# A change to a kernel

A Trainium2 kernel in raw Bass. Each change is traced through the code before it is run; then its result is given, and at the end why.

## The inputs

From the reference program:

~~~python
D_MODEL = 1024
BATCH = 1
SEQ = 256
DEPTH = 1
D_MIX = D_MODEL
D_CONV = D_MIX // 2
CONV_GROUPS = 8
D_GLA = D_MIX - D_CONV
GLA_HEADS = 4
HEAD_V = D_GLA // GLA_HEADS
HEAD_K = HEAD_V // 2
D_GLA_K = GLA_HEADS * HEAD_K
GATE_RANK = 16
GATE_NORMALIZER = 16.0
CHUNK = 64
D_FF = 2816
CONV_WIDTH = 3
EPS = 1e-6
SPLIT_SIZES = (D_CONV, D_CONV, D_CONV,
               D_GLA_K, D_GLA_K, D_GLA, D_GLA,
               GATE_RANK, GATE_RANK)
D_IN = sum(SPLIT_SIZES)
DEPTH_2 = 2
HEAD_DIM = 64
N_HEADS_TOTAL = D_MODEL // HEAD_DIM
N_HEADS_FOX = N_HEADS_TOTAL // 2
N_HEADS_SB = N_HEADS_TOTAL - N_HEADS_FOX
N_HEADS_SWA = N_HEADS_TOTAL
N_KV_SWA = max(1, N_HEADS_SWA // 8)
WINDOW = 128
Q_BLOCK = 128
ROPE_THETA = 500000.0
ROPE_DIM = HEAD_DIM // 4
D_FF_2 = ((8 * D_MODEL // 3 + 127) // 128) * 128
N_EXPERTS = 8
TOP_K = 2
D_FF_EXPERT = 7 * D_MODEL // 2
D_PLE = 256
LN_EPS = 1e-5
N_EVEN = (DEPTH_2 + 1) // 2
N_ODD = DEPTH_2 // 2
DEEPNORM_ALPHA = (2.0 * DEPTH_2) ** 0.25
def setup_inputs(seed=0):
    out = dict(first_inputs(seed))
    for name, value in second_inputs(seed + 1).items():
        if name != "x":
            out[name + "_2"] = value
    return out
def setup_inputs(seed=0):
    import zlib
    import numpy as np
    out = dict(_drawn_inputs(seed))
    spreads = {}
    factors = {'gate_bias_fwd': 3.655, 'gate_bias_bwd': 3.135, 'c_sinks_2': 7.821, 'router_b_2': 6.476}
    for name, (base, spread) in spreads.items():
        noise = np.random.default_rng([zlib.crc32(name.encode()), seed]).standard_normal(out[name].shape)
        drawn = base * np.exp(spread * noise) if base else spread * noise
        out[name] = jnp.asarray(drawn.astype(out[name].dtype))
    for name, factor in factors.items():
        out[name] = (out[name] * factor).astype(out[name].dtype)
    return out
~~~

## The kernel

This version passes the check below. Parts that the changes do not touch are left out, as marked.

~~~python
from contextlib import ExitStack
import concourse.bass as bass
from concourse import mybir
ALU = mybir.AluOpType
ACT = mybir.ActivationFunctionType
F32 = mybir.dt.float32
F32R = mybir.dt.float32r
I32 = mybir.dt.int32
BF16 = mybir.dt.bfloat16
U32 = mybir.dt.uint32
AX_X = mybir.AxisListType.X
P = 128
SEQ, D = 256, 1024
NT = SEQ // P
KD = D // P
NB = 512
# ... lines 17 to 19 left out
GLA_HEADS, HEAD_K, HEAD_V, GLA_CHUNK, RANK = 4, 64, 128, 64, 16
N_GK = GLA_HEADS * HEAD_K
C_GB, C_GC, C_GV, C_Q, C_K, C_V, C_GO, C_LR = 0, 512, 1024, 1536, 1792, 2048, 2560, 3072
# ... lines 23 to 48 left out
def weight_plan(w):
    def wide(m, k, n0, n):
        step = min(k, CHUNK // n) if n < NB else CHUNK // NB
        return (n0, n, [(k0, min(step, k - k0), m) for k0 in range(0, k, step)])
    def project(m, k, n):
        return [wide(m, k, n0, min(NB, n - n0)) for n0 in range(0, n, NB)]
    def gated(m):
        out = []
        for n0 in range(0, D_FF, NB):
            n = min(NB, D_FF - n0)
            out += [wide(m, KD, n0, n), wide(m, KD, D_FF + n0, n)]
        return out
    def ple(i):
        return [wide(w["ple_proj"][i], D_PLE // P, n0, NB) for n0 in range(0, D, NB)] + \
            [wide(w["ple_gate"][i], KD, n0, NB) for n0 in range(0, D, NB)]
# ... lines 64 to 73 left out
MOE_PAIRS = D_EXP // NB
# ... lines 75 to 77 left out
def build(nc, a, out, upto="end"):
# ... lines 79 to 98 left out
    LOOPS = {"w_in": (3, 2 * NB), "w_up": (5, NB), "ffn_up": (5, NB)}
    with ExitStack() as ctx:
# ... lines 101 to 135 left out
        busy = ones_tri[:].bitcast(BF16)
# ... lines 137 to 142 left out
        head_gain = sb("head_gain", [P, HEAD_V])
# ... lines 144 to 153 left out
        (p0, logd, tmp0, cum, e1, e2, e3, qk0, conv_w, gate_w, dec, ss8) = layout(
            at_phase, ("p0", [P, NT, D_IN], F32), ("logd", [P, NT, NB], F32), ("tmp0", [P, NT, NB], F32),
# ... lines 156 to 159 left out
        (kout, st, lrt) = layout(
            o_logd, ("kout", [P, NT, NB], F32),
            ("st", [P, 2, 2, 2 * NT, P], F32),
            ("lrt", [2 * RANK + 1, SEQ], F32))
        (state, q_half) = layout(
            at_xt, ("state", [P, 4, 4, HEAD_V], F32), ("q_half", [P, 2, 4, SEQ], F32))
# ... lines 166 to 185 left out
        (busy_first,) = layout(at_phase, ("busy_first", [P, NB], BF16))
        (sig, p_out) = layout(at_phase, ("sig", [P, 2, NT, NB], F32), ("p_out", [P, NT, D], F32))
        (xn_hi, xn_lo, xg_hi, xg_lo, mh_hi, mh_lo, mg, mh, rw, rw_hi, rw_lo) = layout(
            at_phase, ("xn_hi", [P, NT, D], F32R), ("xn_lo", [P, NT, D], F32R), ("xg_hi", [P, KD, P], F32R),
            ("xg_lo", [P, KD, P], F32R), ("mh_hi", [P, KE, P], F32R), ("mh_lo", [P, KE, P], F32R),
            ("mg", [P, NB], F32), ("mh", [P, 2, NB], F32), ("rw", [P, KD, N_EXP], F32), ("rw_hi", [P, KD, N_EXP], F32R),
# ... lines 192 to 196 left out
        psum = ctx.enter_context(nc.psum_tensor("psum", [P, 8, NB], F32))
        acc = [[psum[:, 2 * s + t, :] for t in range(NT)] for s in range(2)]
        scr = psum[:, 4:8, :]
        def sb_bank(g, u):
            return psum[:, 4 + 2 * (g % SB_SETS) + u, :]
        def sb_banks(g):
            b_ = 4 + 2 * (g % SB_SETS)
            return psum[:, b_:b_ + 2, 0:SCW]
        def acc_t(s, c_):
            return psum[:, 2 * s + c_ // 2, (c_ % 2) * SEQ:(c_ % 2 + 1) * SEQ]
        def acc_tall(s, nc_):
            return psum[:, 2 * s:2 * s + -(-nc_ // 2), :].rearrange("p b (f n) -> p (b f) n", n=SEQ)
        N_BEFORE_MOE = chunk0.get("moe", N_STATIC)
        R_ITEM = MOE_CHUNKS // RING
        def item_width(k):
            down = MOE_UP_CHUNKS <= k < MOE_CHUNKS
            return NB * MOE_DOWN[(k - MOE_UP_CHUNKS) % len(MOE_DOWN)] if down else CHUNK
# ... lines 214 to 245 left out
        def _(sp):
# ... lines 247 to 261 left out
            if "moe" in live:
                def expert(e, r):
                    k = N_BEFORE_MOE
                    for j in range(MOE_PAIRS):
                        for n0 in (j * NB, D_EXP + j * NB):
                            for k0 in (0, 4):
                                load(k, r, moe_up[bass.ds(e, 1), k0 * P:(k0 + 4) * P, n0:n0 + NB]
                                     .rearrange("e (k p) n -> p (e k) n", p=P), 4, NB)
                                k += 1
                    for n0 in (0, NB):
                        k0 = 0
                        for nk in MOE_DOWN:
                            load(k, r, moe_down[bass.ds(e, 1), k0 * P:(k0 + nk) * P, n0:n0 + NB]
                                 .rearrange("e (k p) n -> p (e k) n", p=P), nk, NB)
# ... lines 276 to 287 left out
            for q in range(2):
                sp.wait_ge(S("ple_added"), 3 + q)
                sp.dma_start(out[0, :, q * NB:(q + 1) * NB].rearrange("(t p) n -> p t n", p=P), x[:, :, q * NB:(q + 1) * NB])\
# ... lines 291 to 300 left out
        def _(pool):
# ... lines 302 to 320 left out
            pool.dma_start(head_gain[:], a["gla_head_norm"].broadcast_to([P, HEAD_V])).then_inc(S("head_gain_landed"), 16)
# ... lines 322 to 344 left out
            gc, gv = p0[:, :, C_GC:C_GC + D_HALF], p0[:, :, C_GV:C_GV + D_HALF]
# ... lines 346 to 359 left out
            pool.tensor_tensor(ya, ya, p0[:, :, C_GB:C_GB + D_HALF], ALU.mult).then_inc(S("ya_ready"), 1)
# ... lines 361 to 407 left out
        def _(act):
# ... lines 409 to 444 left out
            def squares(name):
                for bb, cc, n0, n, ps in phase[name]:
                    round_to(cc + len(ps) + 2)
                    wait_used(act, cc + len(ps))
                    for t in range(NT):
                        col = 8 + NT * (n0 // NB) + t
# ... lines 451 to 463 left out
            evacuate("w_lr", p0)
# ... lines 465 to 469 left out
            evacuate("w_in", p0)
# ... lines 471 to 487 left out
            go = p0[:, :, C_GO:C_GO + D_HALF]
# ... lines 489 to 491 left out
            copy(e2[:], psum[:, 0:4, 0:SEQ], ACT.Square).then_inc(S("o_sq"), 1)
# ... lines 493 to 497 left out
            def up_conv(blocks, r):
                (bg, cg, n0, n, _), (bv, cv, _, _, _) = blocks
                j, nc_ = n0 // NB, n // P
# ... lines 501 to 529 left out
            def softmax(q, probs, smx_):
                act.wait_ge(S("at_negm"), q + 1)
                for h in range(8):
                    for t, (c0, c1) in enumerate(((0, P), (P, SCW))):
                        i = copy(probs[:, h, c0:c1], probs[:, h, c0:c1], ACT.Exp, bias=smx_[:, 1, t, h:h + 1],
# ... lines 535 to 562 left out
            def fox_probs(half):
                act.wait_ge(S("fox_negm"), half + 1)
                for h in range(4 * half, 4 * half + 4):
                    for t, (c0, c1) in enumerate(((0, P), (P, SCW))):
                        copy(s_all[:, h, c0:c1], s_all[:, h, c0:c1], ACT.Exp, bias=smx[:, 1, t, h:h + 1],
# ... lines 568 to 603 left out
            def up_gated(blocks, r):
                (bg, cg, n0, n, _), (bv, cv, _, _, _) = blocks
                j, nc_ = n0 // NB, n // P
# ... lines 607 to 670 left out
            def item(i):
                c0, r = N_BEFORE_MOE, i * R_ITEM
                for j in range(MOE_PAIRS):
                    wait_used(act, c0 + 4 * j + 2, r)
                    if j:
                        act.wait_ge(S("mh_ready"), MOE_PAIRS * i + j)
                    copy(mg[:], psum[:, 2 * (j % 2), :], ACT.Silu).then_inc(S("mg_ready"), 1)
                    rounds(4 * j + 4, 4 * j + 6, r)
                    if j:
                        act.wait_ge(S("mh_t"), MOE_PAIRS * i + j)
                        copy(mh_hi[:, 4 * j - 4:4 * j, :], psum[:, 6 + (j - 1) % 2, :].rearrange("p (k n) -> p k n", n=P))\
# ... lines 682 to 685 left out
                copy(mh_hi[:, 4 * j - 4:4 * j, :], psum[:, 6 + (j - 1) % 2, :].rearrange("p (k n) -> p k n", n=P))\
                    .then_inc(S("mh_hi_ready"), 1)
                k = 4 * j + 4
                for n in range(2):
# ... lines 690 to 692 left out
                    wait_used(act, c0 + end, r)
                    copy(ys_hi[:, n * NB:(n + 1) * NB], psum[:, 4 + n, :], scale=gslot[:, 0:1])\
# ... lines 695 to 720 left out
        def _(dve):
# ... lines 722 to 772 left out
            def add_half(h, part):
                cols = slice(h * NB, (h + 1) * NB)
# ... lines 775 to 779 left out
            def follow_add(name):
                for bb, cc, n0, n, ps in phase[name]:
                    round_to(cc + len(ps) + 2)
                    wait_used(dve, cc + len(ps))
                    add_half(n0 // NB, lambda t: acc[bb % 2][t])
# ... lines 785 to 814 left out
            cum_ps = psum[:, 2:4, :].rearrange("p b (f n) -> p (b f) n", n=SEQ)
# ... lines 816 to 833 left out
            dve.memset(st[:], 0.0)
            dve.drain()
            for d, tri in ((0, tri_fwd), (1, tri_bwd)):
                dve.wait_ge(S("gla_scores"), d + 1)
                dve.copy_predicated(st[:, d].rearrange("p a b n -> p (a b) n"),
                                    tri[:].bitcast(I32).unsqueeze(1).broadcast_to([P, 8, P]),
                                    psum[:, 2 * d:2 * d + 2, :].rearrange("p b (k n) -> p (b k) n", n=P))\
# ... lines 841 to 855 left out
            for t in range(NT):
                go = p0[:, t, C_GO:C_GO + D_HALF].rearrange("p (b n) -> p b n", n=HEAD_V)
                TT(go, go, head_gain[:].unsqueeze(1).broadcast_to([P, GLA_HEADS, HEAD_V]), ALU.mult)
            dve.wait_ge(S("o_sq"), 1)
            dve.reduce_sum(ss8[:, 2, :], e2[:].rearrange("p a (b n) -> p (a b) n", n=HEAD_V), AX_X)
            dve.drain()
            TS(ss8[:, 0, :], ss8[:, 2, :], 1.0 / HEAD_V, RMS_EPS, ALU.mult, ALU.add).then_inc(S("o_ms"), 1)
# ... lines 863 to 865 left out
            o8 = e3[:].rearrange("p a (b n) -> p (a b) n", n=HEAD_V)
            for t in range(NT):
                TT(o8[:, 4 * t:4 * t + 4, :].rearrange("p (a b) n -> p a b n", b=2),
                   psum[:, 2 * t:2 * t + 2, 0:SEQ].rearrange("p a (b n) -> p a b n", n=HEAD_V),
                   ss8[:, 2, 4 * t:4 * t + 4].rearrange("p (a b) -> p a b", b=2).unsqueeze(3).broadcast_to([P, 2, 2, HEAD_V]),
# ... lines 871 to 873 left out
            for t in range(NT):
                heads = lambda v: v.rearrange("p (b a n) -> p a b n", a=2, n=HEAD_V)
                TT(heads(y[:, t, D_HALF:D]), o8[:, 4 * t:4 * t + 4, :].rearrange("p (a b) n -> p a b n", b=2),
                   heads(p0[:, t, C_GO:C_GO + D_HALF]), ALU.mult)
# ... lines 878 to 881 left out
            def up_conv(blocks, r):
                (bg, cg, n0, n, _), (bv, cv, _, _, _) = blocks
                j, nc_ = n0 // NB, n // P
# ... lines 885 to 906 left out
            if "w_up" in live:
                rms_before(2, 2)
                dve.wait_ge(S("cw_turned"), 1)
                dve.tensor_copy(cw[:].rearrange("p j k -> p (j k)"), psum[:, 0, 0:3 * 2 * KF]).then_inc(S("cw_ready"), 1)
# ... lines 911 to 929 left out
            def turned_probs(q):
                for h in range(8):
                    dve.wait_ge(S("at_t"), 8 * q + h + 1)
                    dve.tensor_copy(pt2[:, h % 2, :], psum[:, h % 2, 0:SCW]).then_inc(S("at_pt"), 1)
            def attended(q, smx_, column):
# ... lines 935 to 940 left out
                for t in range(NT):
                    i = TT(y[:, t, column:column + 8 * DH].rearrange("p (h n) -> p h n", n=DH),
                           psum[:, 2 + t, :].rearrange("p (h n) -> p h n", n=DH),
# ... lines 944 to 961 left out
            def fox_scores(half):
                hs = slice(4 * half, 4 * half + 4)
                for h in range(4 * half, 4 * half + 4):
                    dve.wait_ge(S("fox_qk"), h + 1)
                    for t, (c0, c1) in enumerate(((0, P), (P, SCW))):
                        i = STT(s_all[:, h, c0:c1], scr[:, h % 4, c0:c1], cq[:, t, h:h + 1], mask_fox[:, c0:c1],
# ... lines 968 to 1038 left out
            def up_gated(blocks, r):
                (bg, cg, n0, n, _), (bv, cv, _, _, _) = blocks
                j, nc_ = n0 // NB, n // P
# ... lines 1042 to 1117 left out
            def take_item(n):
                dve.wait_ge(S("gathered"), 3 * n + 2)
                dve.tensor_copy(xg_lo[:], psum[:, 2:4, :].rearrange("p b (k n) -> p (b k) n", n=P)).then_inc(S("xg_ready"), 1)
            def item(i):
                c0, r = N_BEFORE_MOE, i * R_ITEM
                for j in range(MOE_PAIRS):
# ... lines 1124 to 1127 left out
                    wait_used(dve, c0 + 4 * j + 4, r)
                    if j >= 2:
                        dve.wait_ge(S("mh_t"), MOE_PAIRS * i + j - 1)
                    TT(mh[:, j % 2, :], mg[:], psum[:, 2 * (j % 2) + 1, :], ALU.mult).then_inc(S("mh_ready"), 1)
# ... lines 1132 to 1137 left out
                for n in range(2):
# ... lines 1139 to 1142 left out
                    o = slice(n * NB, (n + 1) * NB)
                    STT(ys_lo[:, o], psum[:, 4 + n, :], gslot[:, 0:1], ys_hi[:, o].bitcast(F32), ALU.mult, ALU.subtract)\
                        .then_inc(S("ys_ready"), 1)
                take_item(i + 1)
                for t in range(NT):
                    dve.wait_ge(S("scattered"), 2 * i + t + 1)
                    TT(y[:, t, :], y[:, t, :], psum[:, 4 * t:4 * t + 2, :].rearrange("p b n -> p (b n)"), ALU.add)\
# ... lines 1150 to 1152 left out
            def lo_h(i, j):
                dve.wait_ge(S("mh_hi_ready"), MOE_PAIRS * i + j + 1)
                TT(mh_lo[:, 4 * j:4 * j + 4, :], psum[:, 6 + j % 2, :].rearrange("p (k n) -> p k n", n=P),
# ... lines 1156 to 1165 left out
            if "moe" in live:
# ... lines 1167 to 1233 left out
                    dve.reduce_sum(eidf[:, k:k + 1], tmp8, AX_X)
                    for src, dst in ((rank1, sc), (comb, cc_)):
                        TT(hot1, src, pick.unsqueeze(1).broadcast_to([P, NT, N_EXP]), ALU.mult)
                        dve.drain()
                        dve.reduce_sum(dst[:, :, N_EXP + k], hot1, AX_X)
                        dve.drain()
                    TS(sc[:, :, N_EXP + k], sc[:, :, N_EXP + k], -1.0 - P, None, ALU.add)
                    dve.drain()
                dve.tensor_copy(route_i[:, 0:3], eidf[:, 0:3])
                dve.drain().then_inc(S("routed"), 1)
                n_items = dve.value_load(route_i[0:1, 3:4], min_val=N_EXP, max_val=ITEMS)
                with dve.Fori(0, ITEMS) as i:
                    with dve.If(i < n_items):
                        item(i)
                    dve.end_ifs()
                me.cap = N_STATIC
                for t in range(NT):
                    for h in range(2):
                        dve.bn_stats(bn[:, t, h, :], y[:, t, h * NB:(h + 1) * NB])
                layer_norm(7, 10, y)
            if "ple1" in live:
                r = n_items * R_ITEM
                me.chunk += RING
                ple(1, 10, r)
        @block.tensor
        def _(pe):
            pe.sem_inc(S("w_used"), RING)
            mm = pe.matmul
            def rows_chunk(bl, i, hi, lo, rc=0, between=None):
                bb, cc, n0, n, ps = bl
                k0, nk, _ = ps[i]
                kmax = ps[-1][0] + ps[-1][1] - 1
                slot = (cc + i) % RING
                pe.wait_ge(S("lo_ready"), RING + cc + i + 1 + RING * rc)
                for kk in range(nk):
                    k = k0 + kk
                    wh = w_hi[:, slot, kk * n:(kk + 1) * n]
                    wl = w_lo[:, slot, kk * n:(kk + 1) * n]
                    for t in range(NT):
                        o = acc[bb % 2][t][:, 0:n]
                        mm(o, hi(k, t), wh, start=(k == 0), stop=False)
                        mm(o, hi(k, t), wl, start=False, stop=False)
                        m = mm(o, lo(k, t), wh, start=False, stop=(k == kmax))
                    if between:
                        between(k)
                m.then_inc(S("w_used"), 1)
            def wait_acc(bb, r=0):
                pe.wait_ge(S(f"acc_free{bb % 2}"), bb // 2 + 1 + r)
            def products(bl, r, hi, lo, r4=None, used=None):
                ra = 0 if r4 is not None else r
                rc = r if r4 is None else r4
                wait_acc(bl[0], ra)
                for i, (k0, _, _) in enumerate(bl[4]):
                    if used:
                        used(k0)
                    rows_chunk(bl, i, hi, lo, rc)
            def cols_chunk(bl, i, r=0):
                bb, cc, n0, n, ps = bl
                k0, nk, _ = ps[i]
                slot = (cc + i) % RING
                pe.wait_ge(S("lo_ready"), RING + cc + i + 1 + RING * r)
                for kk in range(nk):
                    k = k0 + kk
                    for c_ in range(-(-n // P)):
                        w_ = min(P, n - c_ * P)
                        cols = slice(kk * n + c_ * P, kk * n + c_ * P + w_)
                        o = acc_t(bb % 2, c_)[0:w_, :]
                        mm(o, w_hi[:, slot, cols], xt_hi[:, k, :], start=(k == 0 and c_ % 2 == 0), stop=False,
                           skip_group_check=True)
                        mm(o, w_hi[:, slot, cols], xt_lo[:, k, :], start=False, stop=False, skip_group_check=True)
                        m = mm(o, w_lo[:, slot, cols], xt_hi[:, k, :], start=False, stop=(k == KD - 1),
                               skip_group_check=True)
                m.then_inc(S("w_used"), 1)
            def products_t(bl, r):
                wait_acc(bl[0], r)
                for i in range(len(bl[4])):
                    cols_chunk(bl, i, r)
            xh = lambda k, t: xt_hi[:, k, t * P:(t + 1) * P]
            xl = lambda k, t: xt_lo[:, k, t * P:(t + 1) * P]
            hh = lambda k, t: ht_hi[:, k, t * P:(t + 1) * P]
# ... lines 1314 to 1322 stand in the diff
                    pe.wait_ge(S("busy_ready"), 1)
                    keep_warm(BEFORE[m], 7, busy_first)
                    pe.wait_ge(S("ident_ready"), 1)
                else:
                    if m == 1:
                        pe.wait_ge(S("tri_ready"), 1)
                    keep_warm(BEFORE[m])
                for t in range(NT):
                    if t and m:
                        keep_warm(4)
                    pe.wait_ge(S("t_source"), NT * m + t + 1)
                    for g in range(2):
                        for k in range(4):
                            i = turn(scr[:, 2 * t + g, k * P:(k + 1) * P], src[:, t, (4 * g + k) * P:(4 * g + k + 1) * P])
                        i.then_inc(S("t_ready"), 1)
                if m not in (0, 6, 10):
                    keep_warm(7, 3)
                pe.wait_ge(S("xt_ready"), 4 * (m + 1))
            def project(name, hi, lo, used=None):
                split_loop(pe, name, lambda blocks, r: [products(b_, r, hi, lo, used=used) for b_ in blocks])
            operand(0, y)
            project("w_lr", xh, xl)
            wait_phase_evacuated(pe, "w_lr")
            for t in range(NT):
                i = turn(scr[0:2 * RANK, 0, t * P:(t + 1) * P], p0[:, t, C_LR:C_LR + 2 * RANK])
            i.then_inc(S("lr_t"), 1)
            pe.wait_ge(S("lrt_ready"), 1)
            pe.wait_ge(S("lrt_ones"), 1)
            pe.wait_ge(S("gate_w_landed"), 64)
            for t in range(NT):
                i = mm(scr[:, 2 + t, :], lrt[:, t * P:(t + 1) * P], gate_w[:], start=True, stop=True)
            i.then_inc(S("gate_pre"), 1)
            project("w_in", xh, xl)
            wait_phase_evacuated(pe, "w_in")
            pe.wait_ge(S("logd_ready"), 1)
            pe.wait_ge(S("tri_ready"), 1)
            for g in range(4):
                for t in range(NT):
                    o = (g % 2) * SEQ + t * P
                    i = mm(psum[:, 2 + g // 2, o:o + P], logd[:, t, g * P:(g + 1) * P], (tri_fwd if g < 2 else tri_bwd)[:],
                           start=True, stop=True)
            i.then_inc(S("cum_t"), 1)
            for f in range(4):
                for t in range(NT):
# ... lines 1367 to 1372 stand in the diff
                for h in range(GLA_HEADS):
                    lane = slice(HEAD_K * (h % 2), HEAD_K * (h % 2 + 1))
                    for t in range(NT):
                        o = ((h // 2) * NT + t) * P
                        i = mm(psum[:, 2 * d + h % 2, o:o + P], e2[lane, 2 * d + h // 2, t * P:(t + 1) * P],
                               e1[lane, 2 * d + h // 2, t * P:(t + 1) * P], start=True, stop=True)
                i.then_inc(S("gla_scores"), 1)
            pe.wait_ge(S("k_out"), 1)
            for t in range(NT):
# ... lines 1382 to 1387 stand in the diff
                    lane = slice(GLA_CHUNK * (c_ % 2), GLA_CHUNK * (c_ % 2 + 1))
                    for hp in range(2):
                        h = 2 * (g % 2) + hp
                        i = mm(kv_place(g, c_)[HEAD_K * hp:HEAD_K * (hp + 1), :],
# ... lines 1392 to 1397 stand in the diff
            for t in range(NT):
                for h in range(GLA_HEADS):
                    o = psum[:, 2 * t + h % 2, (h // 2) * HEAD_V:(h // 2 + 1) * HEAD_V]
                    v = p0[:, t, C_V + h * HEAD_V:C_V + (h + 1) * HEAD_V]
                    lane = slice(HEAD_K * (h % 2), HEAD_K * (h % 2 + 1))
                    parts = [(st[:, d, h % 2, (h // 2) * NT + t, :], v) for d in range(2)]
                    for c_ in (2 * t, 2 * t + 1):
                        for d in range(2):
                            if c_ != (0 if d == 0 else 3):
                                g = 2 * d + h // 2
                                parts.append((q_half[lane, c_ % 2, g, t * P:(t + 1) * P], state[lane, g, c_, :]))
                    for k, (l, r_) in enumerate(parts):
                        i = mm(o, l, r_, start=(k == 0), stop=(k == len(parts) - 1))
                i.then_inc(S("gla_o"), 1)
            operand(1, y)
            project("w_out", xh, xl)
            def up(blocks, r):
                for b_ in blocks:
                    products_t(b_, r)
            if "w_up" in live:
                pe.wait_ge(S("cw_landed"), 16)
                wait_phase_evacuated(pe, "w_out")
                for j in range(3):
                    i = pe.transpose(psum[:, 0, j * 2 * KF:(j + 1) * 2 * KF], cw_rows[:, j, :], ident[0:2 * KF, 0:2 * KF])
                i.then_inc(S("cw_turned"), 1)
                operand(2, y)
# ... lines 1424 to 1429 stand in the diff
                    if q or h >= 4:
                        pe.wait_ge(S("at_s"), 8 * q + h - 3 if h >= 4 else 8 * q)
                    b_ = scr[:, h % 4, :]
                    for t, (c0, c1) in enumerate(((0, P), (P, SCW))):
                        i = mm(b_[:, c0:c1], queries(h)[:, t * P:(t + 1) * P], keys(h)[:, 0:c1 - c0], start=True, stop=True)
                    i.then_inc(S("at_qk"), 1)
            def attend(q, probs, values, pt_):
                def pv(h):
                    pe.wait_ge(S("at_pt"), 8 * q + h + 1)
                    if q and h == 0:
                        pe.wait_ge(S("at_y"), q)
                    o = slice(h * DH, (h + 1) * DH)
                    mm(psum[:, 2, o], pt_[:, h % 2, 0:P], values(h, 0), start=True, stop=True)
                    mm(psum[:, 3, o], pt_[:, h % 2, P:SEQ], values(h, 0), start=True, stop=False)
                    return mm(psum[:, 3, o], pt_[:, h % 2, SEQ:SCW], values(h, 1), start=False, stop=True)
                for h in range(8):
                    pe.wait_ge(S("at_p"), 8 * q + h + 1)
                    if 8 * q + h >= 2:
                        pe.wait_ge(S("at_pt"), 8 * q + h - 1)
                    for k in range(3):
                        i = turn(psum[:, h % 2, k * P:(k + 1) * P], probs[:, h, k * P:(k + 1) * P])
                    i.then_inc(S("at_t"), 1)
                    if h:
                        pv(h - 1)
                pv(7).then_inc(S("at_o"), 1)
            if "ab_in" in live:
                ks_b, qs_b, vs_b, fa_b, ka_b, qa_b, va_b = phase["ab_in"]
                head = lambda m, h: m[DH * (h % 2):DH * (h % 2 + 1), h // 2, :]
                def breaks(g):
                    if g >= SB_SETS:
                        pe.wait_ge(S("sb_taken"), g - SB_SETS + 1)
                    for u in range(2):
                        h = 2 * g + u
                        mm(sb_bank(g, u)[:, 0:SEQ], head(ks_t, h)[:, 0:P], head(qs_t, h), start=True, stop=True)
                        i = mm(sb_bank(g, u)[:, SEQ:SCW], head(ks_t, h)[:, P:SEQ], head(qs_t, h)[:, P:SEQ], start=False, stop=True,
                               skip_group_check=True)
                    i.then_inc(S("sb_z"), 1)
                def exponents(g):
                    pe.wait_ge(S("sb_sp"), g + 1)
                    for u in range(2):
                        o = sb_bank(g, u)
                        s0, s1 = stick[:, g % SB_SETS, u, 0:SEQ], stick[:, g % SB_SETS, u, SEQ:SCW]
                        mm(o[:, P:SEQ], neg_ones[:], s1, start=False, stop=False, skip_group_check=True)
                        mm(o[:, 0:SEQ], neg_from[:], s0, start=False, stop=False, skip_group_check=True)
                        i = mm(o[:, SEQ:SCW], neg_from[:], s1, start=False, stop=True, skip_group_check=True)
                    i.then_inc(S("sb_exponent"), 1)
                def weigh(g):
                    pe.wait_ge(S("sb_a"), g + 1)
                    for u in range(2):
                        h = 2 * g + u
                        v = lambda t: vs[:, t, h * DH:(h + 1) * DH]
                        o = lambda t: sb_bank(g, 0)[:, t * P + u * DH:t * P + (u + 1) * DH]
                        a_ = stick[:, g % SB_SETS, u, :]
                        mm(o(0), a_[:, 0:P], v(0), start=True, stop=True)
                        mm(o(1), a_[:, P:SEQ], v(0), start=True, stop=False)
                        i = mm(o(1), a_[:, SEQ:SCW], v(1), start=False, stop=True)
                    i.then_inc(S("sb_o"), 1)
                def fox_qk(h):
                    if h < 4:
                        pe.wait_ge(S("sb_taken"), 3 + h // 2)
                    else:
                        pe.wait_ge(S("fox_s"), h - 3)
                    b_ = scr[:, h % 4, :]
                    for t, (c0, c1) in enumerate(((0, P), (P, SCW))):
                        mm(b_[:, c0:c1], head(qa_t, h)[:, t * P:(t + 1) * P], head(ka_t, h)[:, 0:c1 - c0], start=(t == 0), stop=False,
                           skip_group_check=True)
                    mm(b_[:, 0:SCW], neg_head[0:N_AB, h, :], gate_hi[:], start=False, stop=False, skip_group_check=True)
                    mm(b_[:, 0:SCW], neg_head[0:N_AB, h, :], gate_lo[:], start=False, stop=True, skip_group_check=True)\
                        .then_inc(S("fox_qk"), 1)
                def fox_turn(h):
                    pe.wait_ge(S("fox_p"), h + 1)
                    if h >= 2:
                        pe.wait_ge(S("fox_pt"), h - 1)
                    for k in range(3):
                        i = turn(acc[va_b[0] % 2][h % 2][:, k * P:(k + 1) * P], s_all[:, h, k * P:(k + 1) * P])
                    i.then_inc(S("fox_t"), 1)
                def fox_pv(h):
                    pe.wait_ge(S("fox_pt"), h + 1)
                    o = slice(h * DH, (h + 1) * DH)
                    to = acc[qa_b[0] % 2]
# ... lines 1510 to 1599 left out
                for g in range(2):
                    scores(g, lambda h: qk2[lane(h), 4 * g + h // 2, :], lambda h: qk2[lane(h), 8 + g, :])
                for g in range(2):
                    attend(g, (s_first, s_more)[g], lambda h, t: p2[:, t, SWA_V + g * DH:SWA_V + (g + 1) * DH], pt2)
            if "c_out" in live:
                operand(8, y)
                project("c_out", xh, xl)
            def gather(part, b0):
                for k in range(KD):
                    for t in range(NT):
                        m = mm(psum[:, b0 + k // 4, (k % 4) * P:(k % 4 + 1) * P], part[:, t, k * P:(k + 1) * P],
                               sel[:, t, :], start=(t == 0), stop=(t == NT - 1))
                m.then_inc(S("gathered"), 1)
            def turn_sel(n):
                pe.wait_ge(S("xg_hi_ready"), n + 1)
                for t in range(NT):
                    turn(psum[:, 6, t * P:(t + 1) * P], sel[:, t, :].bitcast(F32))
                for t in range(NT):
                    m = mm(psum[:, 6, SEQ:SEQ + 1], sel[:, t, :].bitcast(F32), cur_pe[:, t:t + 1], start=(t == 0), stop=(t == NT - 1))
                m.then_inc(S("gathered"), 1)
            def item(i):
                c0, r = N_BEFORE_MOE, i * R_ITEM
                pe.wait_ge(S("xg_ready"), i + 1)
                def chunk(k, o, hi, lo, k0, nk, first, last):
                    pe.wait_ge(S("lo_ready"), RING + c0 + k + 1 + RING * r)
                    slot = (c0 + k) % RING
                    for kk in range(nk):
                        wh, wl = (w[:, slot, kk * NB:(kk + 1) * NB] for w in (w_hi, w_lo))
                        q = k0 + kk
                        mm(o, hi[:, q, :], wh, start=(q == first), stop=False)
                        mm(o, hi[:, q, :], wl, start=False, stop=False)
                        m = mm(o, lo[:, q, :], wh, start=False, stop=(q == last))
                    m.then_inc(S("w_used"), 1)
                def turn_h(j):
                    if j == 0:
                        pe.wait_ge(S("selt_ready"), i + 1)
                    pe.wait_ge(S("mh_ready"), MOE_PAIRS * i + j + 1)
                    if j >= 2:
                        pe.wait_ge(S("mh_split"), MOE_PAIRS * i + j - 1)
                    for k in range(4):
                        m = turn(psum[:, 6 + j % 2, k * P:(k + 1) * P], mh[:, j % 2, k * P:(k + 1) * P])
                    m.then_inc(S("mh_t"), 1)
                for j in range(MOE_PAIRS):
                    if j >= 2:
                        pe.wait_ge(S("mh_ready"), MOE_PAIRS * i + j - 1)
                    elif j == 0:
                        pe.wait_ge(S("y_added"), 2 * i + 1)
                    for h in range(2):
                        for u in range(2):
                            chunk(4 * j + 2 * h + u, psum[:, 2 * (j % 2) + h, :], xg_hi, xg_lo, 4 * u, 4, 0, KD - 1)
                        if h == 0 and j:
                            turn_h(j - 1)
                k = MOE_UP_CHUNKS
                pe.wait_ge(S("y_added"), 2 * i + 2)
                for n in range(2):
                    k0 = 0
                    for nk in MOE_DOWN:
                        pe.wait_ge(S("mh_split"), MOE_PAIRS * i + k0 // 4 + 1)
                        chunk(k, psum[:, 4 + n, :], mh_hi, mh_lo, k0, nk, 0, KE - 1)
                        if k == MOE_UP_CHUNKS:
                            turn_h(MOE_PAIRS - 1)
                        k, k0 = k + 1, k0 + nk
                pe.wait_ge(S("sel_ready"), i + 2)
                gather(xn_hi, 6)
                gather(xn_lo, 2)
                pe.wait_ge(S("ys_ready"), 2 * i + 2)
                for t in range(NT):
                    for n in range(2):
                        for q, part in enumerate((ys_hi, ys_lo)):
                            m = mm(psum[:, 4 * t + n, :], selt[:, t * P:(t + 1) * P], part[:, n * NB:(n + 1) * NB],
                                   start=(q == 0), stop=(q == 1))
                    m.then_inc(S("scattered"), 1)
                turn_sel(i + 1)
            cur_pe = route[:, 232:234]
            if "moe" in live:
                operand(9, x)
                pe.wait_ge(S("rw_split"), 1)
                for k in range(KD):
                    o = scr[0:N_EXP, 0, 0:SEQ]
                    mm(o, rw_hi[:, k, :], xt_hi[:, k, :], start=(k == 0), stop=False)
# ... lines 1680 to 1691 stand in the diff
                mm(scr[:, 1, 8:16], ones[:], sm(0), start=True, stop=False)
# ... lines 1693 to 1703 stand in the diff
                    with pe.If(i < n_items):
                        item(i)
                    pe.end_ifs()
            if "ple1" in live:
                pe.wait_ge(S("y_added"), 2 * n_items + 2)
                ple(1, 10, n_items * R_ITEM)
_INS = ["x", "norm_mix_pre", "norm_mix_post", "norm_ffn_pre", "norm_ffn_post", "w_in", "conv_a", "gate_up_fwd",
        "gate_bias_fwd", "gate_up_bwd", "gate_bias_bwd", "gla_head_norm", "w_out", "w_up", "conv_ffn", "w_down",
        "p_2", "ln_mix_g_2", "ln_mix_b_2", "ln_ffn_g_2", "ln_ffn_b_2", "ab_w_in_2", "ab_b_f_2", "ab_w_out_2",
        "c_w_qkv_2", "c_sinks_2", "c_w_out_2", "ffn_w_gate_up_2", "ffn_w_down_2", "router_w_2", "router_b_2",
        "moe_w_gate_up_2", "moe_w_down_2", "ple_w_gate_2", "ple_w_proj_2"]
UPTO = "end"
def kernel(**inputs):
    import numpy as np
    import concourse.bacc as bacc
    from concourse.bass_utils import run_bass_kernel_spmd as run
    nc = bacc.Bacc("TRN2", target_bir_lowering=False, num_devices=1)
    arrays, args = {}, {}
    for name in _INS:
        arr = np.ascontiguousarray(inputs[name])
        arrays[f"in_{name}"] = arr
        args[name] = nc.dram_tensor(f"in_{name}", arr.shape, mybir.dt.from_np(arr.dtype), kind="ExternalInput").ap()
    inv = np.float32(500000.0) ** (-np.arange(ROPE_HALF, dtype=np.float32) * np.float32(2.0) / np.float32(16.0))
    ang = np.arange(SEQ, dtype=np.float32)[:, None] * inv[None, :].astype(np.float32)
    arrays["in_rope"] = np.stack([np.cos(ang), np.sin(ang)]).astype(np.float32)
    args["rope"] = nc.dram_tensor("in_rope", (2, SEQ, ROPE_HALF), F32, kind="ExternalInput").ap()
    out = nc.dram_tensor("out", (1, SEQ, D), F32, kind="ExternalOutput").ap()
    build(nc, args, out, UPTO)
    r = run(nc, [arrays], core_ids=[0])
    return r.results[0]["out"]
~~~

## The check

Each version is built for the chip and then run in the instruction-level simulator with its race detector on. The run must end, and the outputs must be finite and agree with the reference within bounds. A version can fail by a data race, a semaphore race, a deadlock, NaN or inf, wrong values, a read of memory that it has not written, or a refusal by the build. The simulator fills memory that was never written with NaN and refuses most reads of bytes that still belong to an earlier tile.

## Change 1, to the kernel above

~~~diff
--- before.py
+++ after.py
@@ -1314,9 +1314,9 @@
             hl = lambda k, t: ht_lo[:, k, t * P:(t + 1) * P]
             def turn(o, i):
                 return pe.transpose(o, i, ident[:])
-            def keep_warm(n, bank=7, of=busy):
+            def keep_warm(n, bank=7, of=busy, c0=0):
                 for _ in range(n):
-                    mm(psum[:, bank, :], of[:, 0:P], of[:], start=True, stop=True)
+                    mm(psum[:, bank, c0:NB], of[:, 0:P], of[:, 0:NB - c0], start=True, stop=True)
             BEFORE = (20, 14, 18, 24, 18, 28, 4, 14, 18, 28, 24)
             def operand(m, src):
                 if m == 0:
@@ -1367,6 +1367,7 @@
                     i = turn(scr[:, 1 + f // 2, (f % 2) * SEQ + t * P:(f % 2) * SEQ + (t + 1) * P],
                              p0[:, t, C_Q + f * P:C_Q + (f + 1) * P])
             i.then_inc(S("qk_t"), 1)
+            keep_warm(26)
             pe.wait_ge(S("q_in"), 1)
             pe.wait_ge(S("k_in"), 1)
             for d in range(2):
@@ -1382,6 +1383,7 @@
                 for g in range(4):
                     i = turn(scr[:, 3 * t, g * P:(g + 1) * P], e3[:, g, t * P:(t + 1) * P])
                 i.then_inc(S("kout_t"), 1)
+            keep_warm(4, 5)
             pe.wait_ge(S("kout_ready"), 2)
             for g in range(4):
                 for c_ in ((0, 1, 2) if g < 2 else (3, 2, 1)):
@@ -1392,6 +1394,7 @@
                                kout[lane, c_ // 2, g * P + hp * HEAD_K:g * P + (hp + 1) * HEAD_K],
                                p0[lane, c_ // 2, C_V + h * HEAD_V:C_V + (h + 1) * HEAD_V], start=True, stop=True)
             i.then_inc(S("gla_kv"), 1)
+            keep_warm(28, 7, c0=SEQ)
             pe.wait_ge(S("st_ready"), 2)
             pe.wait_ge(S("q_half_ready"), 1)
             pe.wait_ge(S("state_ready"), 1)
@@ -1424,6 +1427,7 @@
                 pe.wait_ge(S("cw_ready"), 1)
                 split_loop(pe, "w_up", up)
             if "w_down" in live:
+                keep_warm(9)
                 project("w_down", hh, hl, lambda k0: pe.wait_ge(S("ht_ready"), k0 // 4 + 1))
             def scores(q, queries, keys):
                 for h in range(8):
@@ -1680,12 +1684,14 @@
                     mm(o, rw_hi[:, k, :], xt_lo[:, k, :], start=False, stop=False)
                     m = mm(o, rw_lo[:, k, :], xt_hi[:, k, :], start=False, stop=(k == KD - 1))
                 m.then_inc(S("logits"), 1)
+                keep_warm(10, 0)
                 turn_p(1)
                 pe.wait_ge(S("logit_rows_ready"), 1)
                 for t in range(NT):
                     m = pe.transpose(scr[:, 0, SEQ + t * N_EXP:SEQ + (t + 1) * N_EXP], logit_rows[:, t * P:(t + 1) * P],
                                      ident[0:N_EXP, 0:N_EXP])
                 m.then_inc(S("logits_turned"), 1)
+                keep_warm(9, 0)
                 pe.wait_ge(S("chosen"), 1)
                 sm = lambda t: route[:, 80 + 8 * t:88 + 8 * t]
                 mm(scr[:, 1, 0:8], tri_excl[:], sm(0), start=True, stop=True)
@@ -1693,11 +1699,13 @@
                 mm(scr[:, 1, 8:16], tri_excl[:], sm(1), start=False, stop=True)
                 mm(scr[:, 1, 16:24], ones[:], sm(0), start=True, stop=False)
                 mm(scr[:, 1, 16:24], ones[:], sm(1), start=False, stop=True).then_inc(S("ranks"), 1)
+                keep_warm(16, 0)
                 pe.wait_ge(S("sel_ready"), 1)
                 pe.wait_ge(S("ppt_ready"), 2)
                 gather(xn_hi, 6)
                 gather(xn_lo, 2)
                 turn_sel(0)
+                keep_warm(6, 0)
                 pe.wait_ge(S("counted"), 1)
                 n_items = pe.value_load(route_i[0:1, 3:4], min_val=N_EXP, max_val=ITEMS)
                 with pe.Fori(0, ITEMS) as i:
~~~

### Trace

1. Hunks in order.
   - `keep_warm` gains `c0=0`: output `psum[:, bank, c0:NB]`, moving operand `of[:, 0:NB - c0]`.
   - 26 dummies into bank 7 after `qk_t`.
   - 4 into bank 5 after `kout_t`.
   - 28 into bank 7, columns 256:512, after `gla_kv`.
   - 9 into bank 7 before `w_down`.
   - In the router: 10, 9, 16 and 6 into bank 0.
   - No semaphore value changes.

2. Shapes and legality. With `c0=0` the output is 512 fp32 columns, one 2 KiB bank, and the moving operand is 512 bf16 columns, as before. With `c0=SEQ` both are 256 wide. The stationary operand stays `of[:, 0:P]`. `busy` is `ones_tri[:].bitcast(BF16)`. Its writer is not printed, but `pe.wait_ge(S("tri_ready"), 1)` precedes every new call, and later `operand` calls up to m=10 still read it. Legal and already written.

3. Does any dummy clear the bits of an open accumulation? The Trainium skill's PSUM page says a first matmul clears `has_written` over the whole bank and written quadrants, not the data. The kv products use `start=True, stop=True` and are complete. The logits group closes at `stop=(k == KD - 1)` and lies in bank 4. The rank groups lie in bank 5 and have closed. No group is open in bank 0, 5 or 7 at a new call.

4. `keep_warm(26)`, bank 7. The q/k turns go to `scr[:, 1 + f // 2, ...]`: f=0,1 bank 5; f=2,3 bank 6. The last earlier write of bank 7 is `scr[:, 2 + t, :]` at t=1, the gate product. PE has since passed `logd_ready`, which depends on that product being consumed; its producer is unseen. The next use is `scr[:, 3 * t, ...]` at t=1, again bank 7. The PSUM page says matmul writes land in issue order, so the turn overwrites the dummies.

5. `keep_warm(4, 5)`. Bank 5 held turns f=0,1. Can a reader remain? PE passed `q_in` and `k_in` before the scores, and the scores already consume `e1` and `e2`. `q_half_ready` comes later, so if `q_half` read bank 5 directly it would race. Its source is left out, and no printed line shows PSUM feeding it. The `kout_t` data is in banks 4 and 7, so its reader is untouched. Any kv product placed in bank 5 follows in order.

6. `keep_warm(28, 7, c0=SEQ)`. There is no wait between `gla_kv` and these writes, so state readers can be active. `kv_place` is left out. Twelve places of 128 columns are needed; the half-bank restriction suggests that bank 7 columns 0:256 hold live products and 256:512 do not. If so, no bytes are overwritten. Banks 0-3, which DVE reads for `st`, are avoided.

7. Is disjointness of columns enough? The PSUM page warns that TensorE writing a bank × quadrant while another engine reads it collides even at disjoint columns. The dummies cover all four quadrants. If kv data sits in bank 7, that hazard is real on the chip. Neither `kv_place` nor its readers are printed, and whether the simulator flags a shared bank without shared bytes is not stated. This stays the open risk.

8. `keep_warm(9)` before `w_down`, bank 7. Operand 2 filled bank 7 through `scr[:, 3]` at t=1, g=1, and PE waited `xt_ready` at 12 before leaving it. `w_up` accumulates through `acc_t`, banks 0-3. Nothing printed uses bank 7 in between, and `w_down` returns to `acc`.

9. Router dummies, bank 0. `operand(9, x)` waits for `xt_ready` at 40, whose source is x after `c_out`, so the accumulators in banks 0-3 have been consumed. Logits and their turned rows use bank 4, ranks bank 5, gathers banks 6,7 and 2,3, and `turn_sel` bank 6. `turn_p(1)` is not printed; `ppt_ready` is awaited just before the gathers, which fits its using one of their banks rather than bank 0. The first expert item writes bank 0 after the dummies, in order, and waits `y_added` itself.

10. Deadlock: the added instructions neither wait nor increment. Each preceding `then_inc` stays on its producing instruction, so every count stands and no cycle appears.

11. Weighing. No overwritten byte or broken count is shown. The riskiest access is the half-bank write to bank 7 after `gla_kv`; the line closing it at byte level is `psum[:, bank, c0:NB]` with `c0=SEQ`, leaving 0:256 alone. A bank conflict there is the main alternative. A pass is forecast, with moderate confidence.

Verdict before the run: it passes the check (chance of passing: 60 in 100).

### Result

The version failed with a data race.

~~~text
PsumBankConflict: PSUM bank conflict (core 0): DVE READ(psum) and the earlier PE WRITE(psum) both use PSUM bank 7, partitions 0-31, and nothing orders them: the earlier instruction is PE instruction #498 and engine DVE is only synchronized with PE instructions through #470.
Prior Instruction I-4910 :  PE Matmult out=[dt.float32@psum_set+3840:[[4096, 128], [1, 256]]] in=[dt.bfloat16@ones_tri_56_set:[[512, 128], [1, 256]], dt.bfloat16@ones_tri_56_set:[[512, 128], [1, 128]]] start_tensor_calc=True stop_tensor_calc=True tile_size=(128, 128) tile_position=(0, 0) 
Current Instruction I-3121 : DVE TensorScalarPtr out=[dt.float32@state_88_set+1024:[[2048, 128], [1, 128]]] in=[dt.float32@state_88_set+1152:[[2048, 128], [1, 128]], dt.float32@dec_83_set+9:[[16, 128], [1, 1]], dt.float32@psum_set+3584:[[4096, 128], [1, 128]]] op0=AluOpType.mult reverse0=False op1=AluOpType.add reverse1=False apply_transpose=False is_tensor_scalar_addr=False is_scalar_tensor_tensor=True is_tensor_tensor_scan=False negate_second_output=False 
~~~

## Trying a fix

Step 7 found this: the write at 3840 is bank 7, column 256, the 28th dummy of `keep_warm(28, 7, c0=SEQ)`; DVE's read at 3584 is column 0 of that bank, ordered only through #470, 28 instructions earlier. The dummies need a released bank: bank 0 after `st_ready`.

~~~diff
--- before.py
+++ after.py
@@ -1395,6 +1395,6 @@
                                p0[lane, c_ // 2, C_V + h * HEAD_V:C_V + (h + 1) * HEAD_V], start=True, stop=True)
             i.then_inc(S("gla_kv"), 1)
-            keep_warm(28, 7, c0=SEQ)
             pe.wait_ge(S("st_ready"), 2)
+            keep_warm(28, 0, c0=SEQ)
             pe.wait_ge(S("q_half_ready"), 1)
             pe.wait_ge(S("state_ready"), 1)
~~~

The scores fill bank 0, and their printed reader is the `copy_predicated` into `st`, which likely raises `st_ready`. After that wait the dummies meet no reader, and the `gla_o` products follow them in order, in columns 0:256. DVE's state reads in bank 7 are left alone. Counts stand. What remains is a second conflict hidden by the first, most likely in bank 5 or around `turn_p(1)` in the router, whose banks are unprinted. Chance of passing: 80 in 100.

The patched version passed the check.

The run confirms that bank 0 is free for the dummies after `st_ready`; that `copy_predicated` raises that semaphore was a guess at left-out lines. It was a simulator run, not one on a chip. "The 28th dummy" holds only if #470 is the last kv product, which is likely. The patch cures the conflict and keeps all 28 dummies, but gives up their overlap with the wait on `st_ready`. The other hunks were not tested alone.

## Why change 1 failed

The deciding rule comes from the message and the Trainium skill's PSUM page: PE and VectorE accesses conflict by bank and 32-partition quadrant, not by column. Before the change PE issued no matmul between `gla_kv` and its wait on `state_ready`, so no PE write could meet DVE's reads of bank 7 there.

A chip can be harmed: the page reports `PSUM_COLLISION` and mostly wrong data for colliding readers, disjoint columns included, when the streams overlap.

The trace in hindsight. Step 7 found the hazard and then left it as "the open risk", on the ground that the simulator's handling of a shared bank was not stated. That ground was true, since the check as printed names a data race and does not mention PSUM banks; the run settles it. Step 11 then closed the risk "at byte level" with `psum[:, bank, c0:NB]`, although a column split closes nothing under the rule that step 7 cited. It named a bank conflict as the main alternative and still forecast a pass; that forecast was false.

The remaining doubt was whether bank 7 held kv data. `kv_place` is left out, but `c0=SEQ` is given in only this new call, a strong sign that the lower half was live. The later `pe.wait_ge(S("state_ready"), 1)` suggests that PE had not yet learned that the readers were done; the line that raises `state_ready` is left out.

Step 5 raised a conditional race on bank 5. The patched version keeps `keep_warm(4, 5)` there, and no conflict was reported.

To carry over. When filler matmuls go between a producer's increment and the wait for its readers to finish, check that VectorE and ScalarE can no longer be reading or writing in their bank and quadrants. Writing only the unused columns does not separate them.
